# Scalar engine schedule between layers: draining the value projection alongside the second normalisation, with a new staging buffer and store semaphore

A Trainium2 kernel in raw Bass, reviewed for correctness before it was run.

## The reference

~~~python
import jax, jax.numpy as jnp
from jax import lax
import numpy as np
D_MODEL = 1024
BATCH = 1
SEQ = 1024
DEPTH = 2
N_A_LAYERS = DEPTH // 2
N_B_LAYERS = DEPTH - N_A_LAYERS
PLE_DIM = 256
CONV_WIDTH = 31
CONV_EXPAND = 2
CONV_CH = CONV_EXPAND * D_MODEL
HEAD_DIM = 64
N_HEADS = D_MODEL // HEAD_DIM
ATTN_WIDTH = N_HEADS * HEAD_DIM
DILATION_GROUPS = ((128, 1), (512, 4), (2048, 16))
N_GROUPS = len(DILATION_GROUPS)
ROPE_THETA = 500000.0
ROPE_DIM = HEAD_DIM // 4
EPS = 1e-6
NEG_INF = -1e30
kernel_name = "yoco_conformer_dilated_hybrid"
def rmsnorm(x, g):
    xf = x.astype(jnp.float32)
    y = xf * lax.rsqrt(jnp.mean(xf * xf, axis=-1, keepdims=True) + EPS)
    return (y * g.astype(jnp.float32)).astype(x.dtype)
def layernorm(x, g, b):
    xf = x.astype(jnp.float32)
    mu = jnp.mean(xf, axis=-1, keepdims=True)
    var = jnp.mean(jnp.square(xf - mu), axis=-1, keepdims=True)
    y = (xf - mu) * lax.rsqrt(var + EPS) * g.astype(jnp.float32) + b.astype(jnp.float32)
    return y.astype(x.dtype)
def rope_partial(x, pos):
    half = ROPE_DIM // 2
    inv = ROPE_THETA ** (-jnp.arange(half, dtype=jnp.float32) * (2.0 / ROPE_DIM))
    ang = pos.astype(jnp.float32)[:, None] * inv[None, :]
    cos = jnp.cos(ang)[None, :, None, :]
    sin = jnp.sin(ang)[None, :, None, :]
    xf = x.astype(jnp.float32)
    x1 = xf[..., :half]
    x2 = xf[..., half:ROPE_DIM]
    out = jnp.concatenate([x1 * cos - x2 * sin, x1 * sin + x2 * cos, xf[..., ROPE_DIM:]], axis=-1)
    return out.astype(x.dtype)
def mixer_a(u, w_in, conv_w, conv_b, ln_g, ln_b, w_out):
    a, b, z = jnp.split(u @ w_in, 3, axis=-1)
    glu = a * jax.nn.sigmoid(b)
    y = lax.conv_general_dilated(
        glu, conv_w[:, None, :], window_strides=(1,),
        padding=[(CONV_WIDTH - 1, 0)],
        dimension_numbers=('NWC', 'WIO', 'NWC'),
        feature_group_count=CONV_CH)
    y = jax.nn.silu(layernorm(y + conv_b, ln_g, ln_b))
    return (y * jax.nn.silu(z)) @ w_out
def dilated_attention(q, k, v, span, dil):
    B, S, H, Dh = q.shape
    L = S // dil
    nb = -(-L // span)
    Lp = nb * span
    pad = Lp - L
    N = B * dil
    def to_res(t):
        return t.reshape(B, L, dil, H, Dh).transpose(0, 2, 1, 3, 4).reshape(N, L, H, Dh)
    qb = jnp.pad(to_res(q), ((0, 0), (0, pad), (0, 0), (0, 0))).reshape(N, nb, span, H, Dh)
    kp = jnp.pad(to_res(k), ((0, 0), (span, pad), (0, 0), (0, 0)))
    vp = jnp.pad(to_res(v), ((0, 0), (span, pad), (0, 0), (0, 0)))
    def band(t):
        return jnp.concatenate([t[:, :Lp].reshape(N, nb, span, H, Dh),
                                t[:, span:].reshape(N, nb, span, H, Dh)], axis=2)
    kb, vb = band(kp), band(vp)
    s = jnp.einsum('nbqhd,nbkhd->nbhqk', qb, kb).astype(jnp.float32) * (Dh ** -0.5)
    qi = jnp.arange(span)[:, None]
    kj = jnp.arange(2 * span)[None, :]
    dist = qi - kj + span
    key_idx = jnp.arange(nb)[:, None] * span + jnp.arange(2 * span)[None, :] - span
    mask = ((dist >= 0) & (dist <= span))[None] & (key_idx >= 0)[:, None, :]
    s = jnp.where(mask[None, :, None], s, NEG_INF)
    lse = jax.nn.logsumexp(s, axis=-1)
    prob = jnp.exp(s - lse[..., None])
    o = jnp.einsum('nbhqk,nbkhd->nbqhd', prob.astype(v.dtype), vb)
    o = o.reshape(B, dil, Lp, H, Dh)[:, :, :L].transpose(0, 2, 1, 3, 4).reshape(B, S, H, Dh)
    lse = lse.transpose(0, 1, 3, 2).reshape(B, dil, Lp, H)[:, :, :L]
    lse = lse.transpose(0, 2, 1, 3).reshape(B, S, H)
    return o, lse
def mixer_b(u, w_in, q_g, w_out, k_sh, v_sh, pos):
    B, S, _ = u.shape
    proj = u @ w_in
    q_all = proj[..., :N_GROUPS * ATTN_WIDTH].reshape(B, S, N_GROUPS, N_HEADS, HEAD_DIM)
    gate = proj[..., N_GROUPS * ATTN_WIDTH:]
    outs, lses = [], []
    for g, (window, dil) in enumerate(DILATION_GROUPS):
        q = rope_partial(rmsnorm(q_all[:, :, g], q_g[g]), pos)
        o, lse = dilated_attention(q, k_sh, v_sh, window // dil, dil)
        outs.append(o)
        lses.append(lse)
    wts = jax.nn.softmax(jnp.stack(lses, axis=0), axis=0)
    o = jnp.einsum('gbsh,gbshd->bshd', wts.astype(outs[0].dtype), jnp.stack(outs, axis=0))
    return (o.reshape(B, S, ATTN_WIDTH) * jax.nn.silu(gate)) @ w_out
def setup_inputs(seed: int = 0) -> dict:
    key = jax.random.key(seed)
    ks = jax.random.split(key, 20)
    f32 = jnp.float32
    def nrm(k, shape, fan_in):
        return jax.random.normal(k, shape, f32) * (fan_in ** -0.5)
    def gain(k, shape):
        return 1.0 + 0.02 * jax.random.normal(k, shape, f32)
    return {
        "x": jax.random.normal(ks[0], (BATCH, SEQ, D_MODEL), f32),
        "p": jax.random.normal(ks[1], (DEPTH, BATCH, SEQ, PLE_DIM), f32),
        "norm_g": gain(ks[2], (DEPTH, D_MODEL)),
        "w_in_a": nrm(ks[3], (N_A_LAYERS, D_MODEL, 3 * CONV_CH), D_MODEL),
        "conv_w": nrm(ks[4], (N_A_LAYERS, CONV_WIDTH, CONV_CH), CONV_WIDTH),
        "conv_b": 0.02 * jax.random.normal(ks[5], (N_A_LAYERS, CONV_CH), f32),
        "ln_g": gain(ks[6], (N_A_LAYERS, CONV_CH)),
        "ln_b": 0.02 * jax.random.normal(ks[7], (N_A_LAYERS, CONV_CH), f32),
        "w_out_a": nrm(ks[8], (N_A_LAYERS, CONV_CH, D_MODEL), CONV_CH),
        "kv_norm_g": gain(ks[9], (D_MODEL,)),
        "w_kv": nrm(ks[10], (D_MODEL, 2 * ATTN_WIDTH), D_MODEL),
        "k_norm_g": gain(ks[11], (HEAD_DIM,)),
        "w_in_b": nrm(ks[12], (N_B_LAYERS, D_MODEL, (N_GROUPS + 1) * ATTN_WIDTH), D_MODEL),
        "q_norm_g": gain(ks[13], (N_B_LAYERS, N_GROUPS, HEAD_DIM)),
        "w_out_b": nrm(ks[14], (N_B_LAYERS, ATTN_WIDTH, D_MODEL), ATTN_WIDTH),
        "ple_norm_g": gain(ks[15], (DEPTH, D_MODEL)),
        "w_ple_gate": nrm(ks[16], (DEPTH, D_MODEL, D_MODEL), D_MODEL),
        "w_ple_proj": nrm(ks[17], (DEPTH, PLE_DIM, D_MODEL), PLE_DIM),
    }
def reference(x, p, norm_g, w_in_a, conv_w, conv_b, ln_g, ln_b, w_out_a,
              kv_norm_g, w_kv, k_norm_g, w_in_b, q_norm_g, w_out_b,
              ple_norm_g, w_ple_gate, w_ple_proj):
    B, S, _ = x.shape
    pos = jnp.arange(S)
    k_sh = None
    v_sh = None
    for i in range(DEPTH):
        u = rmsnorm(x, norm_g[i])
        if i < N_A_LAYERS:
            j = i
            h = x + mixer_a(u, w_in_a[j], conv_w[j], conv_b[j], ln_g[j], ln_b[j], w_out_a[j])
        else:
            j = i - N_A_LAYERS
            h = x + mixer_b(u, w_in_b[j], q_norm_g[j], w_out_b[j], k_sh, v_sh, pos)
        ple_gate = jax.nn.sigmoid(rmsnorm(h, ple_norm_g[i]) @ w_ple_gate[i])
        h = h + ple_gate * (p[i] @ w_ple_proj[i])
        if i == N_A_LAYERS - 1:
            k_sh, v_sh = jnp.split(rmsnorm(h, kv_norm_g) @ w_kv, 2, axis=-1)
            k_sh = rope_partial(rmsnorm(k_sh.reshape(B, S, N_HEADS, HEAD_DIM), k_norm_g), pos)
            v_sh = v_sh.reshape(B, S, N_HEADS, HEAD_DIM)
        x = h
    return x
_drawn_inputs = setup_inputs
def setup_inputs(seed=0):
    import zlib
    import numpy as np
    out = dict(_drawn_inputs(seed))
    spreads = {}
    factors = {'norm_g': 6.3,
     'conv_b': 4.745,
     'ln_g': 8.0,
     'ln_b': 8.0,
     'kv_norm_g': 8.0,
     'k_norm_g': 8.0,
     'q_norm_g': 8.0,
     'ple_norm_g': 8.0}
    for name, (base, spread) in spreads.items():
        noise = np.random.default_rng([zlib.crc32(name.encode()), seed]).standard_normal(out[name].shape)
        drawn = base * np.exp(spread * noise) if base else spread * noise
        out[name] = __import__('jax').numpy.asarray(drawn.astype(out[name].dtype))
    for name, factor in factors.items():
        out[name] = (out[name] * factor).astype(out[name].dtype)
    return out
~~~

## The kernel before

This version passed the check below.

Parts that the change does not touch are left out, as marked.

~~~python
from contextlib import ExitStack
import numpy as np
import concourse.bass as bass
from concourse import mybir
F32 = mybir.dt.float32
F32R = mybir.dt.float32r
BF16 = mybir.dt.bfloat16
ALU = mybir.AluOpType
ACT = mybir.ActivationFunctionType
AX = mybir.AxisListType
P = 128
D = 1024
S = 1024
CH = 2 * D
TAPS = 31
HEAD = 64
ROPE = HEAD // 4
PLE = 256
GROUPS = 3
EPS = 1e-6
HALF = 512
KT = D // P
CT = CH // P
PK = PLE // P
PAIRS = KT
PAD = TAPS - 1
SIDE = 7
STAGES = ((1, 3), (3, 5), (5, 7))
LEAD = 3
HI_SIDE = 3 * CT
MAIN = TAPS - SIDE
B_ABZ = 0
B_OUTA = B_ABZ + 3 * CT
B_PROJ0 = B_OUTA + 2 * KT
B_GATE0 = B_PROJ0 + 2
B_V = B_GATE0 + KT
B_K = B_V + KT
B_QG = B_K + KT
B_OUTB = B_QG + 4 * PAIRS
B_PROJ1 = B_OUTB + KT
B_GATE1 = B_PROJ1 + 2
BLOCKS = B_GATE1 + KT
V_NORM = 0
V_PLE = V_NORM + 2 * KT
V_KV = V_PLE + 2 * KT
V_CB = V_KV + KT
V_LNG = V_CB + CT
V_LNB = V_LNG + CT
V_KG = V_LNB + CT
V_QG = V_KG + 1
V_CW = V_QG + GROUPS
VECS = V_CW + CT * TAPS
RES = 4
QB = S // HALF
SPAN = 128
STEPS = [(b, hh, r) for b in range(QB) for hh in range(2) for r in range(RES)]
NEAR = HALF + SPAN
FAR = 2 * SPAN
MASKS = RES * NEAR + 2 * FAR
SPLIT = 10
EARLY = 11
GONE = 6
# ... lines 63 to 66 left out
def build(nc, xT, pT, vecs_in, w_in, cs_in, ident_in, blk_in, hind_in, mask_in, out):
    z_dram = nc.dram_tensor("z_dram", (CT * P, S), F32, kind="Internal").ap()
    k_dram = nc.dram_tensor("k_dram", (KT * P, S), F32, kind="Internal").ap()
    v_dram = nc.dram_tensor("v_dram", (KT * P, S), F32, kind="Internal").ap()
    o_dram = nc.dram_tensor("o_dram", (KT * P, S), F32, kind="Internal").ap()
    h_dram = nc.dram_tensor("h_dram", (P, KT * S), F32, kind="Internal").ap()
    with ExitStack() as ctx:
        KB = 1024
        size = 207 * KB + 512
        arena = ctx.enter_context(nc.sbuf_tensor("arena", [P, size], mybir.dt.uint8))
# ... lines 77 to 81 left out
        H_AT, U_AT, Y_AT, W_AT, T_AT = 0, 32 * KB, 96 * KB, 160 * KB, 184 * KB
        H = at("H", [P, KT, S], F32, H_AT)
        U = at("U", [P, 2 * KT, S], F32R, U_AT)
        Y = at("Y", [P, CT, S], F32, Y_AT)
        YR = at("YR", [P, CT, S], F32R, Y_AT)
# ... lines 87 to 101 left out
        R = at("R", [P, S], F32, t); t += 4 * KB
        SIG = at("SIG", [P, S], F32, t); t += 4 * KB
        TMP = at("TMP", [P, S], F32, t); t += 4 * KB
        GLU = at("GLU", [P, S], F32, t); t += 4 * KB
# ... lines 106 to 108 left out
        sum_sq = at("sum_sq", [P, S], F32, H_AT + 24 * KB + 256)
        sum_y = GLU
        masks = at("masks", [P, MASKS], BF16, T2)
        sg = at("sg", [P, 2, S], F32, T2 + 6 * KB)
        otok = at("otok", [P, QB * RES, P], F32, T2 + 14 * KB)
        small = at("small", [P, 16], F32, T2 + 18 * KB)
        lsum = at("lsum", [P, 2], F32, T2 + 18 * KB + 64)
        cos = at("cos", [P, S], F32, H_AT)
        sin = at("sin", [P, S], F32, H_AT + 4 * KB)
        raw_g = at("raw_g", [P, S], F32, H_AT + 8 * KB)
        sqr = at("sqr", [P, S], F32, H_AT + 12 * KB)
        r_k = at("r_k", [P, S], F32, H_AT + 16 * KB)
        shuf = at("shuf", [P, S], F32, H_AT + 20 * KB)
        roped = at("roped", [P, S], F32, H_AT + 24 * KB)
        gbuf = at("gbuf", [P, S], F32, H_AT + 24 * KB)
        obuf = at("obuf", [P, S], F32, H_AT + 28 * KB)
        kpair = at("kpair", [P, 2, S], F32, U_AT)
        vpair = at("vpair", [P, 2, S], F32, U_AT + 8 * KB)
        vtok = at("vtok", [P, 2 * KT, P], F32, U_AT + 16 * KB)
        qbuf = at("qbuf", [P, 2, GROUPS, S], F32, U_AT + 24 * KB)
        prob = at("prob", [P, 2, NEAR + 2 * FAR], F32, U_AT + 48 * KB)
        probT = at("probT", [P, 2, NEAR + FAR], F32, U_AT + 57 * KB)
        assert 57 * KB + 2 * (NEAR + FAR) * 4 <= 64 * KB
        psum = ctx.enter_context(nc.psum_tensor("psum", [P, 8 * HALF], F32))
        G = [psum[:, 0:S], psum[:, S:2 * S]]
        CONV = [psum[:, 2 * S:3 * S], psum[:, 3 * S:4 * S]]
        E2 = psum[:, 2 * S:3 * S]
        STAT = psum[:, 3 * S:4 * S]
        SC = psum[:, 2 * HALF:5 * HALF]
        PT = psum[:, 5 * HALF:7 * HALF]
        MISC = psum[:, 7 * HALF:8 * HALF]
        def sem(name):
            return ctx.enter_context(nc.semaphore(name))
        w_raw_in = [sem(f"w_raw_in{s}") for s in range(2)]
        w_hi_done = sem("w_hi_done")
        w_hi_side = sem("w_hi_side")
        w_split = sem("w_split")
        zero_set = sem("zero_set")
        gemm_done = sem("gemm_done")
        c_vecs, c_x, c_misc, c_ones = sem("c_vecs"), sem("c_x"), sem("c_misc"), sem("c_ones")
        n_sq, n_log, n_root, n_tmp, n_hi, n_lo = (sem(s) for s in ("n_sq", "n_log", "n_root", "n_tmp", "n_hi", "n_lo"))
        stat0 = sem("stat0")
        sig_ready, glu_ready, conv_step, y_ready = (sem(s) for s in ("sig_ready", "glu_ready", "conv_step", "y_ready"))
        z_ready, z_stored, sq_ready, stat_ready = (sem(s) for s in ("z_ready", "z_stored", "sq_ready", "stat_ready"))
        sums_zero, part_first, prod_ready, part_add, sum_add, sq_add, x_back = (
            sem(s) for s in ("sums_zero", "part_first", "prod_ready", "part_add", "sum_add", "sq_add", "x_back"))
        glu_pad, mean_copied, conv_odd = sem("glu_pad"), sem("mean_copied"), sem("conv_odd")
        ln_step, ln_log, ln_root = sem("ln_step"), sem("ln_log"), sem("ln_root")
        z_back = [sem("z_back0"), sem("z_back1")]
        y_cent, y_norm, y_silu, yz_ready, yz_hi, yz_lo = (sem(s) for s in ("y_cent", "y_norm", "y_silu", "yz_ready", "yz_hi", "yz_lo"))
        h_mix, h_sq, h_stat = sem("h_mix"), sem("h_sq"), sem("h_stat")
        p_in, p_hi, p_lo, proj_done, pp_ready = (sem(s) for s in ("p_in", "p_hi", "p_lo", "proj_done", "pp_ready"))
        gate_sig, gate_mul, h_gate, g_sq, g_stat = (sem(s) for s in ("gate_sig", "gate_mul", "h_gate", "g_sq", "g_stat"))
        v_ready, h_stored, rope_in = (sem(s) for s in ("v_ready", "h_stored", "rope_in"))
        v_stored = [sem("v_stored0"), sem("v_stored1")]
        k_gain, k_sq, k_stat, k_log, k_root, k_chain, k_ready, k_stored = (
            sem(s) for s in ("k_gain", "k_sq", "k_stat", "k_log", "k_root", "k_chain", "k_ready", "k_stored"))
        q_gain, q_sq, q_stat, q_kept, q_log, q_root, q_chain, q_ready = (
            sem(s) for s in ("q_gain", "q_sq", "q_stat", "q_kept", "q_log", "q_root", "q_chain", "q_ready"))
        gate_exp, gate_raw, gate_chain, gate_ready = (
            sem(s) for s in ("gate_exp", "gate_raw", "gate_chain", "gate_ready"))
        kv_in = [sem("kv_in0"), sem("kv_in1")]
        mask_in_s = sem("mask_in_s")
        v_turned, v_tok = sem("v_turned"), sem("v_tok")
        sc_near, sc_ready, sc_max, m_chain, p_part, p_sum = (
            sem(s) for s in ("sc_near", "sc_ready", "sc_max", "m_chain", "p_part", "p_sum"))
        pt_ready, pt_copied, o_ready, l_chain, o_tok = (sem(s) for s in ("pt_ready", "pt_copied", "o_ready", "l_chain", "o_tok"))
        ot_ready, o_gated, o_stored = sem("ot_ready"), sem("o_gated"), sem("o_stored")
        o_back, h_back, h_rest, o_hi, o_lo = (sem(s) for s in ("o_back", "h_back", "h_rest", "o_hi", "o_lo"))
        out_done = sem("out_done")
        sq_buf = (GLU, SIG)
        block = ctx.enter_context(nc.Block())
        @block.sync
        def _(sp):
            def load(n, s):
                sp.dma_start(W_raw[:, s, :], w_in[bass.ds(n * P, P), :]).then_inc(w_raw_in[s], 16)
            for s in range(2):
                load(s, s)
            with sp.Fori(1, BLOCKS // 2) as j:
                for s in range(2):
                    sp.wait_ge(w_raw_in[s], j * 16)
                    sp.wait_ge(w_split, j * 2 + (s - 1))
                    load(j * 2 + s, s)
        @block.gpsimd
        def _(pool):
            def split(n, j, s, reuse, before=0):
                pool.wait_ge(w_raw_in[s], (j + 1) * 16)
                if reuse:
                    pool.wait_ge(gemm_done, n - 1)
                pool.tensor_tensor(zero[:, 1:2], zero[:, 0:1], zero[:, 0:1], ALU.add)
                pool.tensor_copy(W_hi[:, s, :], W_raw[:, s, :]).then_inc(w_hi_done, 1)
                pool.wait_ge(w_hi_done, n + (1 - before))
                pool.tensor_tensor(W_lo[:, s, :], W_raw[:, s, :], W_hi[:, s, :].bitcast(F32),
                                   ALU.subtract).then_inc(w_split, 1)
            pool.memset(zero[:, :], 0.0).then_inc(zero_set, 1)
            pool.wait_ge(zero_set, 1)
            for s in range(2):
                split(s, 0, s, False)
            pool.memset(sum_y[:, :], 0.0).then_inc(sums_zero, 1)
            pool.wait_ge(n_lo, KT)
            pool.memset(sum_sq[:, :], 0.0).then_inc(sums_zero, 1)
            pool.wait_ge(sums_zero, 2)
            def add_products(c, par, lo, hi):
                for k in range(lo, hi):
                    pool.wait_ge(prod_ready, c * (SIDE - 1) + k)
# ... lines 214 to 246 left out
            channel(3, 1, True, False)
            with pool.Fori(2, CT // 2) as i:
                for u in range(2):
                    channel(i * 2 + u, u, True, False)
# ... lines 251 to 253 left out
            def center(c):
                pool.tensor_tensor(Y[:, c, :], Y[:, c, :], SIG[:, :], ALU.subtract).then_inc(y_cent, 1)
            pool.wait_ge(mean_copied, 1)
            with pool.Fori(0, CT) as c:
                center(c)
            with pool.Fori((3 * CT + 2) // 2, BLOCKS // 2) as j:
                for s in range(2):
                    split(j * 2 + s, j, s, True, HI_SIDE)
        @block.tensor
        def _(pe):
# ... lines 264 to 287 left out
            U_hi, U_lo = U[:, 0:KT, :], U[:, KT:2 * KT, :]
            Y_hi, Y_lo = YR[:, 0:KT, :], YR[:, KT:2 * KT, :]
            O_hi, O_lo = Y_lo, Y_hi
            def add_stat(lhsT, squares, acc, start, stop, signal):
# ... lines 292 to 312 left out
            abz(1, 1, False)
            with pe.Fori(1, CT // 2) as i:
                for u in range(2):
                    abz(i * 2 + u, u, False)
# ... lines 317 to 325 left out
            def out_a_lead():
                for k in range(CT):
                    pe.wait_ge(yz_lo, k + 1)
                    for m in range(LEAD):
                        at_ = k * LEAD + m
                        n, cols = B_OUTA + at_ // KT, slice(at_ % KT * P, at_ % KT * P + P)
                        if at_ % KT == 0:
                            pe.wait_ge(w_split, n + 1)
                        for j, (w, x) in enumerate(((W_hi, U), (W_hi, YR), (W_lo, U))):
                            for h in range(2):
                                half = slice(h * HALF, h * HALF + HALF)
# ... lines 337 to 340 left out
            def out_a(m, par):
                pe.wait_ge(h_mix, m - (LEAD - 1) if m < LEAD + 2 else m - 1)
                block_gemm(m * 2 + B_OUTA, 0, G[par], U, YR, full, stop=False).then_inc(gemm_done, 1)
                block_gemm(m * 2 + (B_OUTA + 1), 1, G[par], U, YR, [(k, k + KT) for k in range(KT)],
                           start=False).then_inc(gemm_done, 1)
            def stream_stat(m, layer, start=False, stop=False):
# ... lines 347 to 357 left out
            def ple(layer, b_proj, b_gate, with_stat):
                done, root = layer * KT, 8 * (1 if layer == 0 else 4)
                for m in range(KT):
# ... lines 361 to 364 left out
                    if m == 0:
                        pe.wait_ge(p_lo, (layer + 1) * PK)
                    last = block_gemm(b_proj + m // 4, m // 4, G[m % 2], YR[:, PK:2 * PK, :],
                                      YR[:, 2 * PK:3 * PK, :], [(m % 4 * PK + k, k) for k in range(PK)])
                    last.then_inc(proj_done, 1)
                    if m % 4 == 3:
# ... lines 371 to 379 left out
                def gate_stat(m, start, stop):
                    if with_stat:
                        feature_stat(m, GLU[:, :], g_stat, start, stop, g_sq)
                gate(0, 0, True)
                gate(1, 1, True)
                gate_stat(1, True, False)
                with pe.Fori(1, KT // 2) as i:
                    for u in range(2):
                        gate(i * 2 + u, u, False)
                        gate_stat(i * 2 + u, False, False)
                gate_stat(KT, False, True)
            ple(0, B_PROJ0, B_GATE0, True)
            def value(m, par):
                pe.wait_ge(v_ready, m - 1)
                block_gemm(m + B_V, par, G[par], U_hi, U_lo, full).then_inc(gemm_done, 1)
            pe.wait_ge(gate_sig, KT)
            block_pair(B_V, 16)
            with pe.Fori(1, KT // 2) as i:
                for u in range(2):
                    value(i * 2 + u, u)
            def key_stat(m):
                pe.wait_ge(k_sq, m)
                add_stat(blk[:, :], sqr[:, :], STAT, True, True, k_stat)
            def key(m, par, lead):
                if lead:
                    pe.wait_ge(v_ready, KT - 1 + par)
                else:
                    pe.wait_ge(k_sq, m - 1)
# ... lines 408 to 412 left out
            key_stat(1)
            with pe.Fori(1, KT // 2) as i:
                for u in range(2):
                    key(i * 2 + u, u, False)
# ... lines 417 to 579 left out
            attend(1, 1, False, True)
            with pe.Fori(1, PAIRS // 2 - 1) as i:
                for u in range(2):
                    attend(i * 2 + u, u, False, True)
# ... lines 584 to 596 left out
        def _(act):
# ... lines 598 to 602 left out
            act.wait_ge(c_x, 16)
            with act.Fori(0, KT) as k:
                act.activation(Y[:, k, :], H[:, k, :], ACT.Square).then_inc(n_sq, 1)
            def inverse_root(logged, signal, n, src, dst, bias=0.0):
# ... lines 607 to 609 left out
            def norm_root(n):
                inverse_root(n_log, n_root, n, STAT, R[:, :], eps_d[:, 0:1])
            def norm_hi(instance, dst):
                with act.Fori(0, KT // 2) as i:
                    for u, scratch in enumerate((TMP, SIG)):
                        act.wait_ge(n_tmp, i * 2 + (8 * instance + u + 1))
                        act.activation(dst[:, i * 2 + u, :], scratch[:, :], ACT.Copy).then_inc(n_hi, 1)
            act.wait_ge(stat0, KT)
            act.wait_ge(c_ones, 4)
            norm_root(1)
            norm_hi(0, U)
            def first_product(c, par, warm):
                act.wait_ge(glu_ready, c + 1)
# ... lines 623 to 626 left out
            def side_products(c, par, lo, hi):
                for k in range(lo, hi):
                    if k > 2 or not (isinstance(c, int) and c == 0):
                        act.wait_ge(part_add, c * (SIDE - 1) + (k - 2))
                    act.activation(prod[:, (k + par * (SIDE - 1)) % 2, :], glu[:, par, k:k + S], ACT.Copy,
                                   scale=vec(c * TAPS + (V_CW + k))).then_inc(prod_ready, 1)
            def weights_hi(c, i, u, d):
                off = 3 * u + 2 + d
                act.wait_ge(w_raw_in[off % 2], (i * 3 + (off // 2 + 1)) * 16)
                act.wait_ge(gemm_done, c * 3 + (1 + d))
                act.activation(W_hi[:, off % 2, :], W_raw[:, off % 2, :], ACT.Copy).then_inc(w_hi_side, 1)
            def vec(col):
                return vecs[:, col:col + 1] if isinstance(col, int) else vecs[:, bass.ds(col, 1)]
            def abz(c, i, par, first, warm):
                act.wait_ge(gemm_done, c * 3 + 1)
                if not first:
                    act.wait_ge(glu_ready, c)
                act.activation(SIG[:, :], G[par], ACT.Sigmoid).then_inc(sig_ready, 1)
                weights_hi(c, i, par, 0)
                if not first:
# ... lines 647 to 651 left out
                if not first:
                    act.wait_ge(z_stored, c * 16)
                act.activation(TMP[:, :], G[par], ACT.Silu).then_inc(z_ready, 1)
                weights_hi(c, i, par, 2)
                act.wait_ge(z_ready, c + 1)
                act.dma_start(z_dram[bass.ds(c * P, P), :], TMP[:, :]).then_inc(z_stored, 16)
                if warm:
                    channel_square(c - 2, isinstance(c, int) and c == 2)
# ... lines 660 to 669 left out
            abz(3, 1, 1, False, True)
            with act.Fori(2, CT // 2) as i:
                for u in range(2):
                    abz(i * 2 + u, i, u, False, True)
# ... lines 674 to 677 left out
            act.wait_ge(stat_ready, 1)
            act.activation(SIG[:, :], STAT, ACT.Copy).then_inc(mean_copied, 1)
            act.activation(TMP[:, :], STAT, ACT.Square).then_inc(mean_copied, 1)
            act.wait_ge(stat_ready, 2)
            act.dma_start(H[:, :, :], xT).then_inc(x_back, 16)
            act.wait_ge(ln_step, 2)
            inverse_root(ln_log, ln_root, 1, R[:, :], STAT)
            z_buf = (TMP, GLU)
            def z_load(c, par):
                act.dma_start(z_buf[par][:, :], z_dram[bass.ds(c * P, P), :]).then_inc(z_back[par], 16)
            z_load(0, 0)
            z_load(1, 1)
            def ln_silu(c):
                act.wait_ge(y_norm, c + 1)
                act.activation(Y[:, c, :], Y[:, c, :], ACT.Silu, scale=vecs[:, V_LNG + c:V_LNG + c + 1] if isinstance(c, int) else vecs[:, bass.ds(c + V_LNG, 1)],
                               bias=vecs[:, V_LNB + c:V_LNB + c + 1] if isinstance(c, int) else vecs[:, bass.ds(c + V_LNB, 1)]).then_inc(y_silu, 1)
            def ln_hi(c, par, more):
                act.wait_ge(yz_ready, c + 1)
                act.activation(U[:, c, :], Y[:, c, :], ACT.Copy).then_inc(yz_hi, 1)
                if more:
                    z_load(c + 2, par)
            ln_silu(0)
            with act.Fori(0, CT // 2 - 1) as i:
                for u in range(2):
                    ln_silu(i * 2 + (u + 1))
# ... lines 703 to 706 left out
            def gate_square(m, first):
                act.wait_ge(h_gate, m + 1)
                if not first:
                    act.wait_ge(g_stat, m)
                act.activation(GLU[:, :], H[:, m, :], ACT.Square).then_inc(g_sq, 1)
            def stream_squares(layer):
                for m in range(KT):
                    act.wait_ge(h_mix, layer * KT + m + 1)
                    if m > 1:
                        act.wait_ge(h_stat, layer * KT + m - 1)
                    act.activation(sq_buf[m % 2][:, :], H[:, m, :], ACT.Square).then_inc(h_sq, 1)
            def ple(layer, instance, with_stat):
                done = layer * KT
                act.wait_ge(gemm_done, (B_PROJ0, B_PROJ1)[layer])
                act.dma_start(Y[:, 0:PK, :], pT[:, layer, :, :]).then_inc(p_in, 16)
                act.wait_ge(p_in, (layer + 1) * 16)
                for k in range(PK):
                    act.activation(YR[:, PK + k, :], Y[:, k, :], ACT.Copy).then_inc(p_hi, 1)
                act.wait_ge(h_stat, done + KT)
                norm_root((2, 4)[layer])
                for m in range(KT):
                    act.wait_ge(n_tmp, 8 * instance + m + 1)
                    act.activation(U[:, m, :], (TMP, SIG)[m % 2][:, :], ACT.Copy).then_inc(n_hi, 1)
                    act.wait_ge(proj_done, done + m + 1)
                    act.activation(Y[:, KT + m, :], G[m % 2], ACT.Copy).then_inc(pp_ready, 1)
                def gate(m, par, first):
                    act.wait_ge(gemm_done, m + ((B_GATE0, B_GATE1)[layer] + 1))
                    if not first:
                        act.wait_ge(gate_mul, m + done)
                    act.activation(SIG[:, :], G[par], ACT.Sigmoid).then_inc(gate_sig, 1)
                def square(m, first):
                    if with_stat:
                        gate_square(m, first)
                    else:
                        act.wait_ge(h_gate, m + (done + 1))
                        act.dma_start(out[:, m, :] if isinstance(m, int) else out[:, bass.ds(m, 1), :],
                                      H[:, m, :] if isinstance(m, int) else H[:, bass.ds(m, 1), :]).then_inc(out_done, 16)
                gate(0, 0, True)
                square(0, True)
                gate(1, 1, False)
                square(1, False)
                with act.Fori(1, KT // 2) as i:
                    for u in range(2):
                        gate(i * 2 + u, u, False)
                        square(i * 2 + u, False)
            stream_squares(0)
            ple(0, 1, True)
            act.wait_ge(g_stat, KT)
            norm_root(3)
            norm_hi(2, U)
            norm_hi(3, YR)
            act.wait_ge(n_lo, 32)
            act.dma_start(h_dram, H[:, :, :].rearrange("p k s -> p (k s)")).then_inc(h_stored, 16)
            v_buf = (TMP, SIG)
            def value(m, j, par, first):
                act.wait_ge(gemm_done, m + (B_V + 1))
                if not first:
                    act.wait_ge(v_stored[par], j * 16)
                act.activation(v_buf[par][:, :], G[par], ACT.Copy).then_inc(v_ready, 1)
                act.wait_ge(v_ready, m + 1)
                act.dma_start(v_dram[bass.ds(m * P, P), :], v_buf[par][:, :]).then_inc(v_stored[par], 16)
            value(0, 0, 0, True)
            value(1, 0, 1, True)
            with act.Fori(1, KT // 2) as i:
                for u in range(2):
                    value(i * 2 + u, i, u, False)
            act.wait_ge(h_stored, 16)
            act.dma_start(cos[:, :], cs_in[0]).then_inc(rope_in, 16)
            act.dma_start(sin[:, :], cs_in[1]).then_inc(rope_in, 16)
            def key(m, par, first):
                act.wait_ge(gemm_done, m + (B_K + 1))
                if not first:
                    act.wait_ge(k_chain, m * 4 - 3)
                act.activation(raw_g[:, :], G[par], ACT.Copy, scale=vecs[:, V_KG:V_KG + 1]).then_inc(k_gain, 1)
                if not first:
                    act.wait_ge(k_stat, m)
                act.activation(sqr[:, :], G[par], ACT.Square).then_inc(k_sq, 1)
                act.wait_ge(k_stat, m + 1)
                if not first:
                    act.wait_ge(k_chain, m * 4 - 3)
                inverse_root(k_log, k_root, m + 1, STAT, r_k[:, :], eps_d[:, 0:1])
            def key_store(m):
                act.wait_ge(k_ready, m + 1)
                act.dma_start(k_dram[bass.ds(m * P, P), :], roped[:, :]).then_inc(k_stored, 16)
            key(0, 0, True)
            key(1, 1, False)
            key_store(0)
            with act.Fori(1, KT // 2) as i:
                for u in range(2):
                    key(i * 2 + u, u, False)
                    key_store(i * 2 + (u - 1))
            key_store(KT - 1)
            for u in range(2):
                act.wait_ge(v_stored[u], KT // 2 * 16)
            act.wait_ge(k_stored, KT * 16)
            act.wait_ge(gemm_done, B_QG)
            act.dma_start(masks[:, :], mask_in).then_inc(mask_in_s, 16)
            def load_pair(pair, par):
                act.dma_start(kpair[:, par, :], k_dram[bass.ds(pair * P, P), :]).then_inc(kv_in[par], 16)
                act.dma_start(vpair[:, par, :], v_dram[bass.ds(pair * P, P), :]).then_inc(kv_in[par], 16)
            load_pair(0, 0)
            load_pair(1, 1)
            def query(pair, g, first):
                act.wait_ge(gemm_done, pair * 4 + (B_QG + g + 1))
                if not first:
                    act.wait_ge(q_chain, pair * 9 + (3 * g - 1))
                    act.wait_ge(q_stat, pair * GROUPS + g)
                act.activation(raw_g[:, :], G[0], ACT.Copy, scale=vecs[:, V_QG + g:V_QG + g + 1]).then_inc(q_gain, 1)
                act.activation(sqr[:, :], G[0], ACT.Square).then_inc(q_sq, 1)
            def query_root(pair, par):
                act.wait_ge(q_kept, pair * GROUPS + GROUPS)
                cols = stat[:, par * 48:par * 48 + 48]
                inverse_root(q_log, q_root, pair + 1, cols, cols, eps_d[:, 1:2])
            def gate_part(pair, par):
                act.wait_ge(gemm_done, pair * 4 + (B_QG + 4))
                act.activation(sg[:, par, :], G[0], ACT.Exp, scale=-1.0).then_inc(gate_exp, 1)
                act.activation(gbuf[:, :], G[0], ACT.Copy).then_inc(gate_raw, 1)
            def exps(pair, par, s):
                b, hh, r = STEPS[s]
                act.wait_ge(sc_max, pair * 16 + (s + 1))
                nn, nf = (NEAR, FAR) if b else (HALF, SPAN)
                tile = b * RES + r
                for g, col, n in ((0, 0, nn), (1, C1, nf), (2, C2, nf)):
                    at_ = par * 48 + tile * 6 + hh * 3 + g
                    dst = col if g < 2 else C1 + FAR
                    act.activation(prob[:, s % 2, dst:dst + n], SC[:, col:col + n], ACT.Exp,
                                   bias=small[:, 4:5], scale=stat[:, at_:at_ + 1],
                                   accum_out=small[:, 8 + g:9 + g]).then_inc(p_part, 1)
            def copy_turned(pair, s):
                b, hh, r = STEPS[s]
                n = (NEAR + FAR) if b else (HALF + SPAN)
                act.wait_ge(pt_ready, pair * 16 + (s + 1))
                act.activation(probT[:, s % 2, 0:n], PT[:, 0:n], ACT.Copy).then_inc(pt_copied, 1)
            for g in range(GROUPS):
                query(0, g, g == 0)
            query_root(0, 0)
            act.wait_ge(mask_in_s, 16)
            def attend(pair, par, first, project_next, load_next):
                for s in range(16):
                    exps(pair, par, s)
                    if s > 0:
                        copy_turned(pair, s - 1)
                    elif not first:
                        copy_turned(pair - 1, 15)
# ... lines 851 to 856 left out
                    if s == 5 and not first:
                        act.wait_ge(o_gated, pair * 2)
                        act.dma_start(o_dram[bass.ds((pair - 1) * P, P), :], obuf[:, :]).then_inc(o_stored, 16)
                    if not project_next and s == 7:
                        act.wait_ge(o_stored, pair * 16)
# ... lines 862 to 867 left out
                    if not project_next and s >= SPLIT:
                        if s == SPLIT:
                            act.wait_ge(o_back, (KT - 1) * 16)
                        for k in early_tiles(s):
                            act.activation(YR[:, KT + k, :], Y[:, k, :], ACT.Copy).then_inc(o_hi, 1)
                    if s == 5 and not first:
                        if load_next:
                            load_pair(pair + 1, 1 - par)
            def finish_attention(pair):
                copy_turned(pair, 15)
                act.wait_ge(o_gated, pair * 2 + 2)
                act.activation(YR[:, 2 * KT - 1, :], obuf[:, :], ACT.Copy).then_inc(o_hi, 1)
                act.wait_ge(o_lo, KT)
                act.dma_start(H[:, GONE:KT, :].rearrange("p k s -> p (k s)"),
                              h_dram[:, GONE * S:KT * S]).then_inc(h_rest, 16)
            attend(0, 0, True, True, True)
            attend(1, 1, False, True, True)
            with act.Fori(1, PAIRS // 2 - 1) as i:
                for u in range(2):
                    attend(i * 2 + u, u, False, True, True)
# ... lines 888 to 894 left out
        def _(dve):
# ... lines 896 to 901 left out
            def vec(col):
                return vecs[:, col:col + 1] if isinstance(col, int) else vecs[:, bass.ds(col, 1)]
            def norm(instance, roots, gain, hi, lo):
                dve.wait_ge(n_root, roots)
# ... lines 906 to 908 left out
                def scaled(k, scratch):
                    dve.scalar_tensor_tensor(out=scratch[:, :], in0=H[:, k, :], scalar=vec(k + gain), in1=R[:, :],
                                             op0=ALU.mult, op1=ALU.mult).then_inc(n_tmp, 1)
                def low(k, scratch):
                    dve.wait_ge(n_hi, k + (base_n + 1))
                    dve.tensor_tensor(lo[:, k, :], scratch[:, :], hi[:, k, :].bitcast(F32),
                                      ALU.subtract).then_inc(n_lo, 1)
                scaled(0, TMP)
                scaled(1, SIG)
                with dve.Fori(0, KT // 2 - 1) as i:
                    for u, scratch in enumerate((TMP, SIG)):
                        low(i * 2 + u, scratch)
                        dve.wait_ge(n_lo, i * 2 + (u + base_n + 1))
                        scaled(i * 2 + (u + 2), scratch)
                low(KT - 2, TMP)
                low(KT - 1, SIG)
            dve.wait_ge(c_x, 16)
            norm(0, 1, V_NORM, U[:, 0:KT, :], U[:, KT:2 * KT, :])
# ... lines 927 to 929 left out
            def gate_linear(c, par, warm):
                dve.wait_ge(gemm_done, c * 3 + 2)
                dve.wait_ge(sig_ready, c + 1)
                if warm:
                    dve.wait_ge(y_ready, c - 1)
                    dve.wait_ge(prod_ready, c * (SIDE - 1) - (SIDE - 1))
                dve.tensor_tensor(glu[:, par, PAD:PAD + S], G[1 - par], SIG[:, :], ALU.mult).then_inc(glu_ready, 1)
            def convolve(c, par, first):
                dve.wait_ge(glu_ready, c + 1)
# ... lines 939 to 961 left out
            convolve(1, 1, False)
            with dve.Fori(1, CT // 2 - 1) as i:
                for u in range(2):
                    gate_linear(i * 2 + (u + 1), 1 - u, True)
# ... lines 966 to 970 left out
            dve.wait_ge(mean_copied, 2)
            dve.tensor_tensor(R[:, :], E2, TMP[:, :], ALU.subtract).then_inc(ln_step, 1)
            dve.wait_ge(ln_step, 1)
            dve.tensor_scalar(R[:, :], R[:, :], 0.0, EPS, ALU.max, ALU.add).then_inc(ln_step, 1)
            dve.wait_ge(ln_root, 1)
            z_buf = (TMP, GLU)
            def ln_norm(c):
                dve.wait_ge(y_cent, c + 1)
# ... lines 979 to 983 left out
            def ln_low(c):
                dve.wait_ge(yz_hi, c + 1)
                dve.tensor_tensor(YR[:, c, :], Y[:, c, :], U[:, c, :].bitcast(F32), ALU.subtract).then_inc(yz_lo, 1)
            ln_norm(0)
            ln_norm(1)
# ... lines 989 to 991 left out
            ln_low(0)
            with dve.Fori(1, CT // 2 - 1) as i:
                for u in range(2):
                    ln_norm(i * 2 + (u + 1))
# ... lines 996 to 1014 left out
            def ple(layer, instance):
                done = layer * KT
                for k in range(PK):
                    dve.wait_ge(p_hi, layer * PK + k + 1)
                    dve.tensor_tensor(YR[:, 2 * PK + k, :], Y[:, k, :], YR[:, PK + k, :].bitcast(F32),
                                      ALU.subtract).then_inc(p_lo, 1)
                norm(instance, (2, 4)[layer], V_PLE + layer * KT, U[:, 0:KT, :], U[:, KT:2 * KT, :])
                def gate(m, first):
                    dve.wait_ge(gate_sig, m + (done + 1))
                    if not first:
                        dve.wait_ge(h_gate, m + done)
                    dve.tensor_tensor(TMP[:, :], SIG[:, :], Y[:, m + KT, :], ALU.mult).then_inc(gate_mul, 1)
                    dve.wait_ge(gate_mul, m + (done + 1))
                    dve.tensor_tensor(H[:, m, :], H[:, m, :], TMP[:, :], ALU.add).then_inc(h_gate, 1)
                gate(0, True)
                with dve.Fori(1, KT) as m:
                    gate(m, False)
            lead_acc = (G[0], G[1], E2)
            residual(0)
            ple(0, 1)
            norm(2, 3, V_KV, U[:, 0:KT, :], U[:, KT:2 * KT, :])
            norm(3, 3, V_NORM + KT, YR[:, 0:KT, :], YR[:, KT:2 * KT, :])
            turn = list(range(ROPE // 2, ROPE)) + list(range(ROPE // 2)) + list(range(ROPE, 32))
            def key(m, first):
# ... lines 1039 to 1056 left out
            key(0, True)
            with dve.Fori(1, KT) as m:
                key(m, False)
            def query(pair, par, g, part, first):
# ... lines 1061 to 1134 left out
            def output_low(k, src):
                dve.wait_ge(o_hi, k + 1)
                dve.tensor_tensor(YR[:, k, :], src, YR[:, KT + k, :].bitcast(F32), ALU.subtract).then_inc(o_lo, 1)
            dve.wait_ge(k_stored, KT * 16)
            for g in range(GROUPS):
# ... lines 1140 to 1177 left out
            attend(1, 1, False, True)
            with dve.Fori(1, PAIRS // 2 - 1) as i:
                for u in range(2):
                    attend(i * 2 + u, u, False, True)
# ... lines 1182 to 1190 left out
def kernel(x, p, norm_g, w_in_a, conv_w, conv_b, ln_g, ln_b, w_out_a, kv_norm_g, w_kv, k_norm_g,
           w_in_b, q_norm_g, w_out_b, ple_norm_g, w_ple_gate, w_ple_proj):
    import ml_dtypes
    import concourse.bacc as bacc
    from concourse.bass_utils import run_bass_kernel_spmd
    f = np.float32
# ... lines 1197 to 1224 left out
    vecs = np.concatenate([
        tiles(norm_g), tiles(ple_norm_g), tiles(kv_norm_g), tiles(conv_b), tiles(ln_g), tiles(ln_b),
        np.tile(k_norm_g, 2)[:, None], np.tile(q_norm_g[0], (1, 2)).T,
# ... lines 1228 to 1257 left out
    args = [nc.dram_tensor(k, v.shape, mybir.dt.from_np(v.dtype), kind="ExternalInput").ap()
            for k, v in arrays.items()]
    out = nc.dram_tensor("out_hT", (P, KT, S), F32, kind="ExternalOutput").ap()
# ... lines 1261 to 1265 left out
~~~

## The change

After layer 0 the Scalar engine rounds two normalised copies of H, one for the key and value projections and one for the layer-1 queries. This version starts draining the value projection as soon as the first copy is done and interleaves the first four drains with the rounding of the second copy, so the Tensor engine no longer waits for that copy before it can reuse its accumulators. TMP and SIG stay busy as normalisation scratch in that stretch, so the value tiles are staged in GLU. One semaphore, `v_stored`, now counts the stores.

~~~diff
--- before.py
+++ after.py
@@ -159,9 +159,9 @@
         h_mix, h_sq, h_stat = sem("h_mix"), sem("h_sq"), sem("h_stat")
         p_in, p_hi, p_lo, proj_done, pp_ready = (sem(s) for s in ("p_in", "p_hi", "p_lo", "proj_done", "pp_ready"))
         gate_sig, gate_mul, h_gate, g_sq, g_stat = (sem(s) for s in ("gate_sig", "gate_mul", "h_gate", "g_sq", "g_stat"))
         v_ready, h_stored, rope_in = (sem(s) for s in ("v_ready", "h_stored", "rope_in"))
-        v_stored = [sem("v_stored0"), sem("v_stored1")]
+        v_stored = sem("v_stored")
         k_gain, k_sq, k_stat, k_log, k_root, k_chain, k_ready, k_stored = (
             sem(s) for s in ("k_gain", "k_sq", "k_stat", "k_log", "k_root", "k_chain", "k_ready", "k_stored"))
         q_gain, q_sq, q_stat, q_kept, q_log, q_root, q_chain, q_ready = (
             sem(s) for s in ("q_gain", "q_sq", "q_stat", "q_kept", "q_log", "q_root", "q_chain", "q_ready"))
@@ -753,24 +753,24 @@
             ple(0, 1, True)
             act.wait_ge(g_stat, KT)
             norm_root(3)
             norm_hi(2, U)
-            norm_hi(3, YR)
+            def value(m, first=False):
+                act.wait_ge(gemm_done, m + (B_V + 1))
+                if not first:
+                    act.wait_ge(v_stored, m * 16)
+                act.activation(GLU[:, :], G[m % 2], ACT.Copy).then_inc(v_ready, 1)
+                act.wait_ge(v_ready, m + 1)
+                act.dma_start(v_dram[bass.ds(m * P, P), :], GLU[:, :]).then_inc(v_stored, 16)
+            for m in range(KT // 2):
+                value(m, m == 0)
+                for k in range(2 * m, 2 * m + 2):
+                    act.wait_ge(n_tmp, 24 + k + 1)
+                    act.activation(YR[:, k, :], (TMP, SIG)[k % 2][:, :], ACT.Copy).then_inc(n_hi, 1)
             act.wait_ge(n_lo, 32)
             act.dma_start(h_dram, H[:, :, :].rearrange("p k s -> p (k s)")).then_inc(h_stored, 16)
-            v_buf = (TMP, SIG)
-            def value(m, j, par, first):
-                act.wait_ge(gemm_done, m + (B_V + 1))
-                if not first:
-                    act.wait_ge(v_stored[par], j * 16)
-                act.activation(v_buf[par][:, :], G[par], ACT.Copy).then_inc(v_ready, 1)
-                act.wait_ge(v_ready, m + 1)
-                act.dma_start(v_dram[bass.ds(m * P, P), :], v_buf[par][:, :]).then_inc(v_stored[par], 16)
-            value(0, 0, 0, True)
-            value(1, 0, 1, True)
-            with act.Fori(1, KT // 2) as i:
-                for u in range(2):
-                    value(i * 2 + u, i, u, False)
+            for m in range(KT // 2, KT):
+                value(m)
             act.wait_ge(h_stored, 16)
             act.dma_start(cos[:, :], cs_in[0]).then_inc(rope_in, 16)
             act.dma_start(sin[:, :], cs_in[1]).then_inc(rope_in, 16)
             def key(m, par, first):
@@ -795,10 +795,9 @@
                 for u in range(2):
                     key(i * 2 + u, u, False)
                     key_store(i * 2 + (u - 1))
             key_store(KT - 1)
-            for u in range(2):
-                act.wait_ge(v_stored[u], KT // 2 * 16)
+            act.wait_ge(v_stored, KT * 16)
             act.wait_ge(k_stored, KT * 16)
             act.wait_ge(gemm_done, B_QG)
             act.dma_start(masks[:, :], mask_in).then_inc(mask_in_s, 16)
             def load_pair(pair, par):
~~~

## The check

The check is the build for the chip, then a run in the instruction-level simulator with its race detector on. The run must end, and the outputs must be finite and agree with the reference within bounds. The ways it can end:

A. it passes
B. a data race: two accesses to the same memory (SBUF, PSUM or DRAM) that nothing orders, a PSUM bank conflict among them
C. a semaphore race: a wait that different increments can meet, or an increment or clear that is not ordered with a wait and can change what the wait sees
D. deadlock or hang: instructions wait on each other for ever, whether the build finds the cycle, the simulator stops, or the run times out
E. NaN or inf turns up in an output or on the way
F. wrong values: finite, but they differ from the reference by more than the check allows
G. a read of memory that was never written or still holds another tile's data, or an access out of bounds
H. the build refuses the kernel: no space, an operand or instruction that the hardware rules do not allow, or a check of the builder such as low-precision accumulation
I. the chip stops the program with an error

## The review, before the run

**GLU, the new staging buffer.** Its last earlier use is `gate_square`, which the Scalar engine writes and the Tensor engine reads for the statistic. The line `act.wait_ge(g_stat, KT)` stands before `norm_root(3)`, so all eight reads are over before `value(0)` writes GLU. The earlier roles, `sum_y` and `z_buf`, belong to the conv layer. In the key phase the visible scratch (`raw_g`, `sqr`, `r_k`, `shuf`, `roped`) lies in H's space.

**Reuse of GLU across trips.** `value(m)` waits `v_stored >= m * 16` before it overwrites GLU, so store m-1 has fully landed. `act.wait_ge(v_ready, m + 1)` orders each activation before its store.

**One semaphore for eight stores.** Store m is issued only after the count has reached 16·m, so there is never more than one store in flight on `v_stored`. The Trainium skill's DMA page warns of partial completions when two transfers share a semaphore, and that cannot arise here. The final count is 8·16 = 128, which matches `act.wait_ge(v_stored, KT * 16)`. That wait still precedes the mask load, the `sg` writes and `load_pair`.

**PSUM accumulators.** `B_V` is 74, and the Tensor engine's `value(i * 2 + u, u)` uses `G[par]`, so `G[m % 2]` matches the Tensor engine's parity. The drain waits `gemm_done >= m + 75`. The Tensor engine's `value(m)` waits `v_ready >= m - 1`, so product m-2 has been read before its banks are overwritten. A drain of G[0] beside a product in G[1] touches different banks.

**Cycles between engines.**
- `norm_hi(2, U)` finishes before `value(0)`. The Vector engine can therefore finish all the lows of norm 2 (n_lo = 24) and the first two scaled tiles of norm 3 (n_tmp = 26).
- `block_pair(B_V, 16)` appears to need only norm 2's tiles, judging by the same base argument elsewhere, so 75 and 76 are reached without norm 3.
- The Scalar engine then rounds k = 0, 1. The Vector engine makes lows 0, 1 and scaled 2, 3, which need only n_hi.
- `value(2)` needs v_ready 1, already given. Pool's split of block 76 needs gemm_done 75, also given.
- No Vector engine wait depends on `v_ready` or `v_stored`. The order closes for every m.

**Norm 3 counts.** The old `norm_hi(3, YR)` waited on 8·3 + 2i + u + 1. The new loop waits on `24 + k + 1` for k = 0..7, with the same scratch parity. It raises n_hi from 24 to 32, as `low` expects. TMP and SIG are rewritten only after `low(k)`, which follows n_hi, and the drains no longer touch them.

**Ordering others inherited.** Formerly every `v_ready` implied n_lo = 32. Now only values 4 to 7 do. The Tensor engine's lead key waits `v_ready >= KT - 1 + par`, so 7 or more, which still lies behind `act.wait_ge(n_lo, 32)`. The query products that read YR therefore keep their ordering. Values 2 to 5 read only U and the weights.

**H.** The `h_dram` store still follows n_lo = 32. The `cos` and `sin` loads still wait for `h_stored`, and the key scratch writes follow that wait.

**Build and numerics.** Integer `m` with `bass.ds(m * P, P)` was already used by the old `value(0, ...)`. The arithmetic is unchanged. One semaphore fewer is allocated.

**Least trusted place.** GLU from the last store until `v_stored` reaches 128. The key phase runs during that time, and its Vector engine code is partly unseen. If `key` used GLU as scratch, no wait on `v_stored` would order it against the last store. The visible tiles and the `k_chain` waits suggest it uses `roped` and `shuf`. A hidden `v_stored[...]` index would break the build, but the visible uses were all converted.

Chances: A 92%, B 3%, C 1%, D 1%, E 0.5%, F 1%, G 0.5%, H 1%, I 0%.

Forecast: A

## The result

The version passed the check.

## Why

The run passed. No trial with a part left out is shown, so the following rests on the code.

**GLU must be free when `value(0)` writes it.** Its last earlier use is layer 0's `gate_square`, written by the Scalar engine and read by the Tensor engine in `gate_stat`. `act.wait_ge(g_stat, KT)` stands before `norm_root(3)`, so all eight reads are over.

**GLU is one buffer where two stood before.** `act.wait_ge(v_stored, m * 16)` comes before the activation of trip m. Trip 1 waits for 16, trip 7 for 112. Exactly m stores have been issued by then, so the count is met only when store m-1 has fully landed. `act.wait_ge(v_ready, m + 1)` orders each activation before its own store. A wait one store lower, the natural bound for two buffers, would let the activation write GLU under a store in flight. It would also leave two stores counting on one semaphore.

**The shared count.** Only one value store is outstanding at a time, so no partial increments of two stores mix on `v_stored`. Eight stores give 128, which is `act.wait_ge(v_stored, KT * 16)`, still ahead of the mask load and `load_pair`. The old bound, `KT // 2 * 16` = 64, is already met when store 7 is issued, since `value(7)` waits for 112; kept, that wait would not itself have covered store 7, whose rows of `v_dram` a later `load_pair` reads.

**TMP and SIG.** The Vector engine uses them as scratch for norm 3 while the first four value tiles are drained. Staging those tiles in the old `v_buf` would have raced with `scaled`.

**Progress.**
- In code order the Scalar engine runs `norm_hi(2, U)`, then `value(0)`. The first call raises `n_hi` to 24, which lets norm 2 finish, so the Tensor engine has its operands for blocks 74 and 75.
- Between drains the Scalar engine rounds two tiles of norm 3, waiting for `n_tmp` at 24 + k + 1. The Vector engine produces the first two before it needs any norm 3 rounding, then one more after each of the first six `low` calls.
- No Vector engine wait in the lines shown for these norms is on `v_ready` or `v_stored`.
- `act.wait_ge(n_lo, 32)` stands after the interleaved loop. Placed before it, it would have hung: `n_lo` = 32 needs `n_hi` = 32, which the Scalar engine itself raises in that loop.

**YR and H.** Before the change every `v_ready` followed `n_lo` = 32; now only counts 5 to 8 do. The lead key waits for `v_ready` 7 and 8, so keys, and the queries after them, still follow the second norm. The value products read only U. The `h_dram` store still follows `n_lo` = 32, and `cos` and `sin` still follow `h_stored`.

**PSUM.** The Tensor engine's `value(i * 2 + u, u)` writes `G[u]`, so from m = 2 value m uses `G[m % 2]` on both engines; the first two go through `block_pair`, which is not printed. The Tensor engine's `pe.wait_ge(v_ready, m - 1)` keeps it from overwriting an undrained tile.

The pass does not isolate any one of these waits. Some Vector and Tensor engine lines, among them `block_pair` and the body of the Vector engine's `key`, are not printed. Whether the change saves time is not shown.

## On a chip

The pass speaks for the simulator's timing, and no run on a chip is shown. The Trainium skill's DMA page says that only the full 16 means all data landed, and that two transfers in flight on one semaphore can confuse a wait; the code keeps one value store in flight, so that hazard should not arise. A chip run remains not run.

## The review in hindsight

The forecast was right. The deciding step was "Store m is issued only after the count has reached 16·m, so there is never more than one store in flight on `v_stored`". It settled both the buffer reuse and the shared semaphore with numbers.

The other step that mattered was noticing that an implied ordering had weakened: "Formerly every `v_ready` implied n_lo = 32. Now only values 4 to 7 do." The review then followed the change to its consumer, `pe.wait_ge(v_ready, KT - 1 + par)`, instead of assuming that the old order survived.

One small gap is that the list of GLU's roles leaves out `sq_buf = (GLU, SIG)`, used by `stream_squares`. It does no harm: in layer 0 `act.wait_ge(h_stat, done + KT)` closes those reads before `gate_square` writes GLU, and in layer 1 the squares come long after `v_stored` has reached 128. The doubt left about GLU in the key phase was fair, since the Vector engine's `key` is not printed; the pass gives no sign of a clash.

## What to carry to other kernels

When two staging buffers with a semaphore each become one buffer with one semaphore, recount both bounds: the reuse wait must cover the store just before, and the final wait must cover every store. When work moves ahead of a wait, list what later code drew from that wait through other semaphores, and find the count from which the implication still holds. When an engine interleaves two jobs, check that no wait placed before the loop needs an increment which that same engine makes inside it.
